# A change to a kernel

A Trainium2 kernel in Tile. Each change is traced through the code before it is run; then its result is given, and at the end why.

## The inputs

From the reference program:

~~~python
D_MODEL = 1024
BATCH = 1
SEQ = 256
DEPTH = 2
GRID_W = 64
CTX_LEN = 256
MIX_WIDTH = D_MODEL
F_WIDTH = D_MODEL // 4
F_GROUPS = 4
F_GROUP_DIM = F_WIDTH // F_GROUPS
ATT_WIDTH = D_MODEL // 2
ATT_HEADS = 4
V_DIM = ATT_WIDTH // ATT_HEADS
QK_DIM = V_DIM // 2
ATT_SCALE = QK_DIM ** -0.5
Q_BLOCK = 128
ROPE_HALF = QK_DIM // 2
ROPE_FREQS = ROPE_HALF // 2
ROPE_BASE = 10000.0
LRU_WIDTH = D_MODEL // 4
LRU_BLOCKS = 4
LRU_BLOCK_DIM = LRU_WIDTH // LRU_BLOCKS
LRU_C = 8.0
CONV_W = 4
CONV_LEFT = (CONV_W - 1) // 2
Q_OFF = F_WIDTH
K_OFF = Q_OFF + ATT_HEADS * 2 * QK_DIM
V_OFF = K_OFF + ATT_HEADS * 2 * QK_DIM
Y_OFF = V_OFF + ATT_WIDTH
R_OFF = Y_OFF + LRU_WIDTH
IN_WIDTH = R_OFF + LRU_WIDTH
N_GROUPS = 4
EXPERTS_PER_GROUP = 8
N_EXPERTS = N_GROUPS * EXPERTS_PER_GROUP
TOP_K = 2
D_EXPERT = D_MODEL // 2
MOE_BLOCK = 256
N_MOD = 6
EPS = 1e-6
kernel_name = 'hybrid_fourier_diffattn_rglru_hmoe_dit'
~~~

The reference program's inputs, by name, type and shape:

~~~text
x: float32 [1, 256, 1024]
c: float32 [1, 1024]
ctx: float32 [1, 256, 1024]
c_ctx: float32 [1024]
w_mod: float32 [2, 1024, 6144]
b_mod: float32 [2, 6144]
norm1_g: float32 [2, 1024]
norm2_g: float32 [2, 1024]
w_in: float32 [2, 1024, 2304]
q_norm_g: float32 [2, 64]
k_norm_g: float32 [2, 64]
lambda_q1: float32 [2, 64]
lambda_k1: float32 [2, 64]
lambda_q2: float32 [2, 64]
lambda_k2: float32 [2, 64]
subln_g: float32 [2, 128]
conv_w: float32 [2, 4, 256]
conv_b: float32 [2, 256]
gate_a_w: float32 [2, 2, 4, 64, 64]
gate_a_b: float32 [2, 2, 256]
gate_x_w: float32 [2, 2, 4, 64, 64]
gate_x_b: float32 [2, 2, 256]
lru_lambda: float32 [2, 2, 256]
w_out: float32 [2, 1024, 1024]
w_group: float32 [2, 1024, 4]
b_group: float32 [2, 4]
w_router: float32 [2, 1024, 32]
b_router: float32 [2, 32]
w1: float32 [2, 32, 1024, 512]
w3: float32 [2, 32, 1024, 512]
w2: float32 [2, 32, 512, 1024]
~~~

## The kernel

This version passes the check below. Parts that the changes do not touch are left out, as marked.

~~~python
import math
from contextlib import ExitStack
import concourse.bass as bass
import concourse.tile as tile
from concourse import mybir
from concourse._compat import with_exitstack
FT = mybir.dt.float32
FR = mybir.dt.float32r
BF = mybir.dt.bfloat16
I32 = mybir.dt.int32
AF = mybir.ActivationFunctionType
OP = mybir.AluOpType
AX = mybir.AxisListType
ET = mybir.EngineType
D = 1024
LAYERS = 2
NE = 32
EPS = 1e-6
CAP = 64
N_S = 22
N_W = 11
RING = 1024
IDENT, SELCOL, IOTA, THR, NEGH, ENDA = 0, 128, 224, 288, 295, 299
UTRI, ONES = 0, 128
DFTD, CT, ST, COS, SIN, ENDB = 0, 256, 768, 1280, 1408, 1536
# ... lines 26 to 53 left out
):
    nc = tc.nc
    dbg = dbg or {}
    V, A, G, PE, SP = nc.vector, nc.scalar, nc.gpsimd, nc.tensor, nc.sync
    pp = ctx.enter_context(tc.tile_pool(name="persist", bufs=1))
    sp = ctx.enter_context(tc.tile_pool(name="slots", bufs=N_S))
    wp = ctx.enter_context(tc.tile_pool(name="work", bufs=N_W))
    tp = ctx.enter_context(tc.tile_pool(name="tiny", bufs=1))
    qp = ctx.enter_context(tc.tile_pool(name="psum", bufs=8, space=bass.MemoryType.PSUM))
    def S(dt=FT):
        return sp.tile([128, 2048], dt, name="s", tag="s")
    def W(dt=FT):
        return wp.tile([128, 512], dt, name="w", tag="w")
    def PS():
        return qp.tile([128, 512], FT, name="ps", tag="ps")
    def tiny(shape, tag, bufs=2, dt=FT):
        return tp.tile(shape, dt, name=tag, tag=tag, bufs=bufs)
    def f(ap):
        return ap.bitcast(FT)
    def v3(ap, b):
        return ap.rearrange("p (a b) -> p a b", b=b)
    def mm(o, l, r, start, stop):
        PE.matmul(o, l, r, start=start, stop=stop)
    def tap(name, ap):
        if name in dbg:
            G.dma_start(dbg[name], ap)
    xres = S(), pp.tile([128, 2 * D], FT, name="xres")
    def xr_(tt, c=slice(0, D)):
        return xres[tt // 2][:, tt % 2 * D + c.start:tt % 2 * D + c.stop]
    ca = pp.tile([128, ENDA], FT, name="ca")
    ch = W()[:, 0:128]
    cv = pp.tile([128, CV_END], FT, name="cv")
# ... lines 86 to 92 left out
    ident = ca[:, IDENT:IDENT + 128]
    negh = ca[:, NEGH:NEGH + 4]
    def cvs(a, n):
        return cv[:, a:a + n]
    def rpow(o, a, n):
        G.tensor_tensor(out=o, in0=a, in1=negh[:, 0:n], op=OP.pow)
# ... lines 99 to 101 left out
    def issue(n):
        while state["issued"] < min(n, len(stream)):
            key, src, kk = stream[state["issued"]]
            t = S()
            dst = t[:, 0:2048].rearrange("p (k f) -> p k f", k=kk)
            for i, one in enumerate(src if isinstance(src, list) else [src]):
                SP.dma_start(dst[:, i * one.shape[1]:(i + 1) * one.shape[1]], one)
            loaded[key] = t
            state["issued"] += 1
    def take(key):
        while key not in loaded:
            issue(state["issued"] + 1)
        t = loaded.pop(key)
        state["used"] += 1
        return t
    def ahead(n):
        issue(min(state["used"] + n, state["lim"]))
    def kp(ap):
        return ap.rearrange("(k p) f -> p k f", p=128)
    def s_mod(l, n):
        for h in range(2):
            stream.append((("mod", l, n, h), kp(w_mod[l, h * 512:(h + 1) * 512, n * 512:(n + 1) * 512]), 4))
    def s_in(l, a, n, name, hs=(0, 1)):
        if n == 512:
            for h in hs:
                stream.append((("in", l, name, h), kp(w_in[l, h * 512:(h + 1) * 512, a:a + 512]), 4))
        else:
            stream.append((("in", l, name, 0), kp(w_in[l, :, a:a + n]), 8))
    def s_out(l):
        for c in range(2):
            cs = slice(c * 512, (c + 1) * 512)
            stream.append((("out", l, c, 0), [kp(w_out[l, 0:256, cs]), kp(w_out[l, 768:1024, cs])], 4))
            stream.append((("out", l, c, 1), kp(w_out[l, 256:768, cs]), 4))
    def s_exp(l, e):
        for h in range(2):
            stream.append((("w1", l, e, h), kp(w1[l, e, h * 512:(h + 1) * 512, :]), 4))
            stream.append((("w3", l, e, h), kp(w3[l, e, h * 512:(h + 1) * 512, :]), 4))
        for h in range(2):
            stream.append((("w2", l, e, h), kp(w2[l, e, h * 256:(h + 1) * 256, :]), 2))
# ... lines 141 to 153 left out
        for _, l, n in plan[name, 0]:
            s_mod(l, n)
    for _, l, n in plan["att", 0]:
# ... lines 157 to 165 left out
        for _, l, n in plan[name, 1]:
            s_mod(l, n)
    for _, l, n in plan["att", 1]:
# ... lines 169 to 174 left out
    A.dma_start(lv[:, 0:512].rearrange("p (l v d) -> p l v d", l=2, v=4),
                lamv[None].to_broadcast([128, 2, 4, 64]))
    bm = pp.tile([128, 512], FT, name="bm")
    A.dma_start(bm, b_rows)
    ps = PS()
    PE.transpose(ps[:, 0:CV_END], ch[0:CV_END, :], ident[0:CV_END, 0:CV_END])
    V.tensor_copy(cv, ps[:, 0:CV_END])
    utri = pp.tile([128, 128], BF, name="utri")
    ones = pp.tile([128, 128], BF, name="ones")
    V.tensor_copy(utri, cu[:, UTRI:UTRI + 128])
    V.tensor_copy(ones, cu[:, ONES:ONES + 128])
    self = pp.tile([128, 3], FR, name="self")
    V.tensor_copy(self[:, 0:2], ca[:, SELCOL:SELCOL + 2])
    V.tensor_copy(self[:, 2:3], cu[:, ONES:ONES + 1])
    cond = pp.tile([128, 8, 32], FT, name="cond")
    V.memset(cond, 0.0)
    A.activation(cond[:, :, 0:2].rearrange("p k c -> p c k"), cvs(CV_C, 16).rearrange("p (c k) -> p c k", c=2), AF.Silu)
    hb = pp.tile([128, 16], FT, name="hb")
    sp4 = pp.tile([128, 8], FT, name="sp4")
    lam = pp.tile([128, 2], FT, name="lam")
    subg = pp.tile([128, 2], FT, name="subg")
    def small_terms():
        V.tensor_scalar(hb, cvs(CV_GA, 16), 0.5, None, op0=OP.mult)
# ... lines 198 to 201 left out
        V.tensor_tensor(out=lb, in0=la, in1=lam8, op=OP.min)
        A.activation(lb, lb, AF.Exp)
        V.tensor_scalar(lc, lb, 2.0, None, op0=OP.add)
# ... lines 205 to 212 left out
        V.tensor_scalar(la, la, 0.0, 4.0, op0=OP.max, op1=OP.mult)
        V.scalar_tensor_tensor(sp4, pol, 8.0, la, op0=OP.mult, op1=OP.add)
# ... lines 215 to 218 left out
        V.reduce_sum(ls, lprv, axis=AX.X)
# ... lines 220 to 227 left out
    ab1 = [pp.tile([128, 2, 8, 2], FT, name=f"ab1_{l}") for l in range(LAYERS)]
    bc = {}
    def bcast(pb, col, parts):
        for j, e in enumerate(parts):
            mm(pb, self[:, col:col + 1].to_broadcast([128, 128]), e, j == 0, j == 1)
    def run(g, n=99):
        for _ in range(n):
            if next(g, run) is run:
                return
    def mod_pe(l, n):
# ... lines 238 to 240 left out
        if n >= 4:
            r = l * 8 + n - 4
            mm(ps[0:32, :], ident[:, r:r + 1].to_broadcast([128, 32]), bm, True, False)
        for k in range(8):
            q = 32 * (k % 4)
# ... lines 246 to 248 left out
        if n < 4:
            e = W()
            A.copy(e, ps)
        else:
            e = W(FR), W(FR)
            A.copy(e[0], ps)
            V.tensor_sub(e[1], ps, f(e[0]))
        yield
        yield from mod_rows(l, n, e, g)
    def mod_chunk(l, n):
        g = mod_pe(l, n)
        run(g, 2)
        return lambda: run(g)
    def mod_vec(l, n):
        t = [take(("mod", l, n, 0)), take(("mod", l, n, 1))]
        g = norm2_row(l, n)
        r = l * 8 + n - 4
        for c in range(2 if l == 0 else 1):
            acc = W()
            V.tensor_scalar(acc, bm, ident[:, r:r + 1], None, op0=OP.mult)
            for k in range(8):
                w = t[k // 4][:, (k % 4) * 512:(k % 4 + 1) * 512]
                V.scalar_tensor_tensor(acc, w, cond[:, k, c:c + 1], acc, op0=OP.mult, op1=OP.add)
                if k % VK == VK - 1:
                    yield
            e = W(FR), W(FR)
            A.copy(e[0], acc)
            yield
            V.tensor_sub(e[1], acc, f(e[0]))
            yield
            pb = PS()
            bcast(pb, 2, e)
            yield
            mod_evac(l, n, c, pb, g)
    def mod_of(spec):
        return mod_pe(*spec[1:]) if spec[0] == 1 else mod_vec(*spec[1:])
    def norm2_row(l, n):
        if n // 2 != 4:
            return None
        g = W()
        A.dma_start(g, norm2_g[l:l + 1, n % 2 * 512:(n % 2 + 1) * 512].to_broadcast([128, 512]))
        return g
    def mod_rows(l, n, e, g):
        if n < 4:
            pc = PS()
            for j in range(4):
                mm(pc[:, 2 * j:2 * j + 96], e[:, j * 128:(j + 1) * 128], ca[:, SELCOL:SELCOL + 96], True, True)
            yield
            which, h = n // 2, n % 2
            dst = ab1[l][:, which, h * 4:(h + 1) * 4, :]
            b = cvs(CV_BM + 16 * l + 8 * which + 4 * h, 4)
            V.tensor_tensor(out=dst, in0=pc[:, 0:8].rearrange("p (a c) -> p a c", c=2),
                            in1=b[:, :, None].to_broadcast([128, 4, 2]), op=OP.add)
            if which == 1:
                g1 = cvs(CV_N1 + 8 * l + 4 * h, 4)
                V.tensor_scalar(dst, dst, 1.0, None, op0=OP.add)
                V.tensor_tensor(out=dst, in0=dst, in1=g1[:, :, None].to_broadcast([128, 4, 2]), op=OP.mult)
            return
        for c in range(2 if l == 0 else 1):
            pb = PS()
            bcast(pb, c, e)
            yield
            mod_evac(l, n, c, pb, g)
            yield
    def mod_evac(l, n, c, src, g):
# ... lines 314 to 323 left out
        else:
            A.copy(dst, src)
    def rstd_of(tts, tag):
        ss = tiny([128, 4], tag + "s", 2)
        rs = tiny([128, 4], tag + "r", 2)
        return ss, rs
    def stats(tt, junk, ss, rs):
        A.activation(junk, xr_(tt), AF.Square, accum_out=ss[:, tt:tt + 1])
        G.tensor_scalar(ss[:, tt:tt + 1], ss[:, tt:tt + 1], 1.0 / D, EPS, op0=OP.mult, op1=OP.add)
        rpow(rs[:, tt:tt + 1], ss[:, tt:tt + 1], 1)
    def norm1(l):
        xn = [S(), S()]
        ss, rs = rstd_of(4, "n1")
        for tt in range(4):
            o = xn[tt // 2][:, (tt % 2) * D:(tt % 2 + 1) * D]
            stats(tt, o, ss, rs)
            V.tensor_scalar(o, xr_(tt), rs[:, tt:tt + 1], None, op0=OP.mult)
        return xn
    def xpose(xn, d):
        ps = PS()
        for tt in range(4):
            a = (tt % 2) * D + d * 128
            PE.transpose(ps[:, tt * 128:(tt + 1) * 128], xn[tt // 2][:, a:a + 128], ident)
        return ps
    def hmake(l, src, d, hh, hl):
        t = W()
        for c in range(2):
            cs = slice((1 - c) * 256, (2 - c) * 256)
            A.activation(t[:, cs], src[:, cs], AF.Identity, bias=ab1[l][:, 0, d, c:c + 1], scale=ab1[l][:, 1, d, c:c + 1])
        o = slice((d % 4) * 512, (d % 4 + 1) * 512)
        V.tensor_copy(hh[d // 4][:, o], t)
        V.tensor_sub(hl[d // 4][:, o], t, f(hh[d // 4][:, o]))
    def split(src, n=512):
        wh, wl = W(FR), W(FR)
        A.copy(wh[:, 0:n], src)
        G.tensor_sub(wl[:, 0:n], src, f(wh[:, 0:n]))
        return wh, wl
    def win(l, name, n, hh, hl, outs):
        per = 4 if n == 512 else 8
        t, ws = [None], {}
        def prep(k):
            if k in ws or k > 7:
                return
            if k % per == 0:
# ... lines 368 to 372 left out
            else:
                w = W(FR)
                ws[k] = w[:, 0:n], w[:, n:2 * n]
                A.copy(ws[k][0], src)
                G.tensor_sub(ws[k][1], src, f(ws[k][0]))
        def step(k, part=None):
            prep(k)
            wh, wl = ws[k]
            a = hh[k // 4][:, (k % 4) * 512:(k % 4 + 1) * 512]
            b = hl[k // 4][:, (k % 4) * 512:(k % 4 + 1) * 512]
            for o, first, i, ts in outs[slice(*part) if part else slice(0, 4)]:
                cs = slice(i * 128, (i + 1) * 128)
                if first:
                    mm(o, wh[:, cs], a[:, ts], k == 0, False)
# ... lines 387 to 394 left out
    def mixer(l):
        last = l == LAYERS - 1
        tok = slice(256, 512) if last else slice(0, 512)
        qts = (2, 3) if last else (0, 1, 2, 3)
        nt = len(qts)
        tw, t0 = nt * 128, qts[0]
        def halves(dt=FT):
            if not last:
                return S(dt), S(dt)
            t = S(dt)
            return t[:, 0:D], t[:, D:2 * D]
        def qsl(ap, tt):
            return v3(ap, tw)[:, :, (tt - t0) * 128:(tt - t0 + 1) * 128]
# ... lines 408 to 411 left out
        def rope_tables(i):
            for j in range(2):
                V.tensor_mul(cg[:, i, j], cb[:, COS + j * 64:COS + (j + 1) * 64], qkg[:, i])
                gsw = qkg[:, i].rearrange("p (h s e) -> p h s e", h=2, s=2)
                sn = cb[:, SIN + j * 64:SIN + (j + 1) * 64].rearrange("p (h s e) -> p h s e", h=2, s=2)
                so = sg[:, i, j].rearrange("p (h s e) -> p h s e", h=2, s=2)
                for s in range(2):
                    V.tensor_mul(so[:, :, s], sn[:, :, s], gsw[:, :, 1 - s])
        xn = norm1(l)
        hh, hl = [S(FR), S(FR)], [S(FR), S(FR)]
        if l == 0:
            px = [xpose(xn, d) for d in range(4)]
            xt = S()
            for d in range(4, 8):
                ps = xpose(xn, d)
                (V.tensor_copy if d % 2 else A.copy)(xt[:, (d - 4) * 512:(d - 3) * 512], ps)
            mod_chunk(0, 2)()
            mod_chunk(0, 0)()
        else:
            px = {d: xpose(xn, d) for d in range(2)}
        py = [PS(), PS()]
        pr = [PS(), PS()]
        pf = [None, None]
        ry = win(l, "ry", 512, hh, hl,
                 [(py[0][:, tok], True, 0, tok), (py[1][:, tok], True, 1, tok),
                  (pr[0], True, 2, slice(0, 512)), (pr[1], True, 3, slice(0, 512))])
        A.dma_start(qkg, qk_g[l:l + 1].to_broadcast([128, 2, 64]))
        ry.prep(0)
        fouts = []
        fw = win(l, "f", 256, hh, hl, fouts)
        for d in range(8):
            hmake(l, px[d] if l or d < 4 else xt[:, (d - 4) * 512:(d - 3) * 512], d, hh, hl)
            if l and d < 6:
                px[d + 2] = xpose(xn, d + 2)
            if d == 0:
                pf = [PS(), PS()]
                fouts += [(pf[j][:, tok], True, j, tok) for j in range(2)]
            fw.prep(d)
            if d == 0:
# ... lines 451 to 469 left out
        def conv(h):
            u = pr[h].rearrange("p (s t) -> p s t", s=2)
            o = xr[:, h * 512:(h + 1) * 512].rearrange("p (s t) -> p s t", s=2)
            cw = CV_CW + 8 * l + h
            V.tensor_scalar(o, u, cvs(cw + 2, 1), cvs(CV_CB + 2 * l + h, 1), op0=OP.mult, op1=OP.add)
            V.scalar_tensor_tensor(o[:, :, 1:], u[:, :, :-1], cvs(cw, 1), o[:, :, 1:], op0=OP.mult, op1=OP.add)
            V.scalar_tensor_tensor(o[:, :, :-1], u[:, :, 1:], cvs(cw + 4, 1), o[:, :, :-1], op0=OP.mult, op1=OP.add)
            V.scalar_tensor_tensor(o[:, :, :-2], u[:, :, 2:], cvs(cw + 6, 1), o[:, :, :-2], op0=OP.mult, op1=OP.add)
        def conv_gelu(h):
            y2 = W()
            A.activation(y2[:, tok], py[h][:, tok], AF.Square)
            conv(h)
            yield
            yo = yg[:, h * 512:(h + 1) * 512]
            V.tensor_scalar(y2[:, tok], y2[:, tok], 0.044715, 1.0, op0=OP.mult, op1=OP.add)
            V.tensor_mul(y2[:, tok], y2[:, tok], py[h][:, tok])
            yield
            A.activation(y2[:, tok], y2[:, tok], AF.Tanh, scale=math.sqrt(2.0 / math.pi))
            yield
            V.scalar_tensor_tensor(yo[:, tok], y2[:, tok], 1.0, py[h][:, tok], op0=OP.add, op1=OP.mult)
        ufz = S()
        uf = ufz[:, 0:512], ufz[:, 512:D]
        for j in range(2):
            A.copy(uf[j][:, tok], pf[j][:, tok])
        lru = {}
        def lru_load(h):
            gw = W()
            A.dma_start(gw.rearrange("p (g d o) -> p g d o", g=2, d=2), gates[l, h])
            lru[h] = gw
        def lru_gates(h, d):
            if d == 0:
                lru[h] = S(), S(), lru[h]
            s1, s2, gw = lru[h]
            la, lg = s1[:, d * 512:(d + 1) * 512], s1[:, 1024 + d * 512:1024 + (d + 1) * 512]
            lq, u = s2[:, d * 512:(d + 1) * 512], s2[:, 1024 + d * 512:1024 + (d + 1) * 512]
            xh = xr[:, h * 512:(h + 1) * 512]
            pa, pi = PS(), PS()
            mm(pa, gw[:, d * 128:(d + 1) * 128], xh, True, True)
            mm(pi, gw[:, 256 + d * 128:256 + (d + 1) * 128], xh, True, True)
            yield
            idx = l * 4 + d * 2 + h
            A.activation(lq, pa, AF.Tanh, bias=hb[:, idx:idx + 1], scale=0.5)
            A.activation(u, pi, AF.Tanh, bias=hb[:, 8 + idx:9 + idx], scale=0.5)
            yield
# ... lines 514 to 521 left out
        def lru_rest(h):
            s1, s2, _ = lru.pop(h)
            A.activation(s2[:, 0:1024], s2[:, 0:1024], AF.Sqrt)
            yield
            V.scalar_tensor_tensor(s1[:, 1024:2048], s2[:, 0:1024], 0.5, s1[:, 1024:2048], op0=OP.mult, op1=OP.mult)
            yield
            fwd, bwd = s2[:, 0:512], s2[:, 512:1024]
            V.tensor_tensor_scan(fwd, s1[:, 0:512], s1[:, 1024:1536], 0.0, op0=OP.mult, op1=OP.add)
            for c0, first in ((512, 0.0), (768, bwd[:, 0:1])):
                c = slice(c0, c0 + 256)
                V.tensor_tensor_scan(s2[:, c][:, ::-1], s1[:, c][:, ::-1], s1[:, 1024 + c0:1280 + c0][:, ::-1], first,
                                     op0=OP.mult, op1=OP.add)
            yield
# ... lines 535 to 540 left out
        def parts_of(i, t):
            o = slice(i * tw, (i + 1) * tw)
            A.copy(mixh[1][:, o], t[:, tok])
            yield
            G.tensor_sub(mixl[1][:, o], t[:, tok], f(mixh[1][:, o]))
        def qk_post(i, tt, ps):
# ... lines 547 to 560 left out
            V.tensor_mul(rs, rs, t)
            V.tensor_tensor(out=v3(kn, 64), in0=pv, in1=rs[:, :, None].to_broadcast([128, 8, 64]), op=OP.mult)
            if tt < 2:
                V.tensor_tensor(out=v3(kn, 64), in0=v3(kn, 64), in1=qkg[:, i][:, None, :].to_broadcast([128, 8, 64]), op=OP.mult)
                o = kn
            else:
                o, t2 = W(), W()
                V.tensor_tensor(out=v3(o, 64), in0=v3(kn, 64), in1=cg[:, i, tt - 2][:, None, :].to_broadcast([128, 8, 64]), op=OP.mult)
                kv = kn.rearrange("p (a h s e) -> p a h s e", a=8, h=2, s=2)
                tv = t2.rearrange("p (a h s e) -> p a h s e", a=8, h=2, s=2)
                sv = sg[:, i, tt - 2].rearrange("p (h s e) -> p h s e", h=2, s=2)
                for s in range(2):
                    V.tensor_tensor(out=tv[:, :, :, s], in0=kv[:, :, :, 1 - s],
                                    in1=sv[:, None, :, s].to_broadcast([128, 8, 2, 16]), op=OP.mult)
                V.tensor_add(o, o, t2)
            yield
            yield
            qk_transpose(i, tt, o)
        def qk_transpose(i, tt, o):
            pt = PS()
            for h in range(4):
                PE.transpose(pt[:, h * 128:(h + 1) * 128], o[:, h * 128:(h + 1) * 128], ident)
            if i == 1:
                A.copy(v3(kt, 512)[:, :, tt * 128:(tt + 1) * 128], v3(pt, 128))
            else:
                for m in range(2):
                    r = slice(64 * m, 64 * m + 64)
                    (A.copy if m else V.tensor_copy)(qsl(qz[m], tt)[r], v3(pt, 128)[r])
        def four_a(tt):
            pz = PS()
            for j in range(2):
                mm(pz[:, j * 256:(j + 1) * 256], uf[j][:, tt * 128:(tt + 1) * 128], cb[:, DFTD:DFTD + 256], True, True)
            yield
            A.copy(zz[:, (tt - t0) * 512:(tt - t0 + 1) * 512], pz)
        active, slow = [], []
        def advance():
            for gs in (active, slow):
                for g in list(gs):
                    if next(g, run) is run:
                        gs.remove(g)
# ... lines 601 to 619 left out
        class Step:
            def __init__(self, qt, h):
                self.qt, self.h, self.nk = qt, h, 256 if qt < 2 else 512
            def scores(self):
                nk, h, qt = self.nk, self.h, self.qt
                q = slice(h * tw + (qt - t0) * 128, h * tw + (qt - t0 + 1) * 128)
                self.ps = []
                self.mx = tiny([128, 2], "mx", 4)
                for m in range(2):
                    ps = PS()
                    mm(ps[:, 0:nk], qz[m][:, q], kt[:, h * 512:h * 512 + nk], True, True)
                    self.ps.append(ps)
                    V.reduce_max(self.mx[:, m:m + 1], ps[:, 0:nk], axis=AX.X)
                V.tensor_scalar(self.mx, self.mx, -0.125, None, op0=OP.mult)
            def exps(self):
                self.p = [W(), W()]
                self.rr = tiny([128, 2], "rr", 4)
                for m in range(2):
                    A.activation(self.p[m][:, 0:self.nk], self.ps[m][:, 0:self.nk], AF.Exp, bias=self.mx[:, m:m + 1],
                                 scale=0.125, accum_out=self.rr[:, m:m + 1])
            def mix(self):
                nk, p, rr, h = self.nk, self.p, self.rr, self.h
                if h == 0:
                    ir[self.qt] = tiny([128, 4], "ir", 4)
                cc = tiny([128, 2], "cc", 4)
                V.reciprocal(cc, rr)
                V.tensor_copy(ir[self.qt][:, h:h + 1], cc[:, 0:1])
                V.scalar_tensor_tensor(cc[:, 1:2], cc[:, 1:2], lam[:, l:l + 1], rr[:, 0:1], op0=OP.mult, op1=OP.mult)
                V.scalar_tensor_tensor(p[0][:, 0:nk], p[1][:, 0:nk], cc[:, 1:2], p[0][:, 0:nk], op0=OP.mult, op1=OP.add)
            def turn(self):
                nk, p = self.nk, self.p
                pt = PS()
                for t in range(nk // 128):
                    PE.transpose(pt[:, t * 128:(t + 1) * 128], p[0][:, t * 128:(t + 1) * 128], ident)
                A.copy(p[1][:, 0:nk], pt[:, 0:nk])
            def av(self):
                h, n = self.h, self.nk // 128
                if h == 0:
                    po[self.qt] = PS()
                for t in range(n):
                    mm(po[self.qt][:, h * 128:(h + 1) * 128], self.p[1][:, t * 128:(t + 1) * 128],
                       vt[:, t * 512 + h * 128:t * 512 + (h + 1) * 128], t == 0, t == n - 1)
        def att_rms(qt):
            p, i = po[qt], ir[qt]
            sq = W()
            A.activation(sq, p, AF.Square)
            ss = tiny([128, 4], "as", 2)
            V.reduce_sum(ss, v3(sq, 128), axis=AX.X)
            V.tensor_mul(ss, ss, i)
            V.tensor_mul(ss, ss, i)
            V.tensor_scalar(ss, ss, 1.0 / 128, EPS, op0=OP.mult, op1=OP.add)
            fs = tiny([128, 4], "af", 2)
            rpow(fs, ss, 4)
            return sq, fs
        def att_norm(qt, sq, fs):
            V.tensor_mul(fs, fs, ir[qt])
            V.tensor_tensor(out=v3(sq, 128), in0=v3(po[qt], 128), in1=fs[:, :, None].to_broadcast([128, 4, 128]), op=OP.mult)
        def att_out(qt, sq):
            pt = PS()
            for h in range(4):
                PE.transpose(pt[:, h * 128:(h + 1) * 128], sq[:, h * 128:(h + 1) * 128], ident)
            t = W()
            A.activation(t, pt, AF.Identity, scale=subg[:, l:l + 1])
            tap(f"att{l}{qt}", t)
            oh, ol = qsl(mixh[0], qt), qsl(mixl[0], qt)
            V.tensor_copy(oh, v3(t, 128))
            G.tensor_sub(ol, v3(t, 128), f(oh))
# ... lines 687 to 694 left out
        qouts, vouts = [], []
        qw, vw = win(l, "q", 512, hh, hl, qouts), win(l, "v", 512, hh, hl, vouts)
        def phase(w, name, start, then=None):
            mods = dict(zip(AT[name][l], plan[name, l]))
# ... lines 699 to 721 left out
            while active:
                advance()
        kw = win(l, "k", 512, hh, hl, kouts)
        kw.prep(0)
        kw.prep(1)
        phase(kw, "k", lambda k: [conv_gelu(k)] if k < 2 else [], qw)
        pq += [PS() for _ in range(nt)]
        qouts += [(pq[i], False, tt, None) for i, tt in enumerate(qts)]
        phase(qw, "q", lambda k: [qk_post(1, k, pk[k])] if k < 4 else [], vw)
        pv_ += [PS() for _ in range(4)]
        vouts += [(pv_[tt], False, tt, None) for tt in range(4)]
        zz = ufz[:, D:2 * D] if last else S()
        phase(vw, "v", lambda k: ([qk_post(0, qts[k], pq[k])] if k < nt else []) +
              ([four_a(qts[k - 8 + nt])] if 8 - nt <= k else []))
        steps[0].mix()
        for tt in range(4):
            (A.copy if tt % 2 else V.tensor_copy)(vt[:, tt * 512:(tt + 1) * 512], pv_[tt])
        tap(f"kt{l}", kt)
        tap(f"qz{l}", qz[0])
        tap(f"vt{l}", vt)
        mixh, mixl = halves(FR), halves(FR)
        todo = [[] for _ in range(n + 1)]
        def at(i, fn, *a):
            todo[i].append(lambda: fn(*a))
        def mods(i):
            g = mod_of(plan["att", l][i])
            next(g)
            ahead(LOOK_ATT)
            yield
            yield from g
# ... lines 752 to 764 left out
        for j in range(1, n):
# ... lines 766 to 785 left out
            advance()
        while active or slow:
            advance()
        def ends():
            steps[-2].av()
            steps[-1].turn()
            yield
            steps[-1].av()
            e = att_rms(qts[-1])
            yield
            att_norm(qts[-1], *e)
            yield
            att_out(qts[-1], e[0])
        return mixh, mixl, raw, pre, ends()
    def proj_prep(l, mixh, mixl, raw, pre, ends):
        tts = (2, 3) if l == LAYERS - 1 else (0, 1, 2, 3)
        nt = len(tts)
        r = {"tts": tts, "nt": nt}
        wg = W()
        G.memset(wg[:, 288:352], 0.0)
        A.dma_start(wg[:, 0:288].rearrange("p (k f) -> p k f", f=36), kp(w_gr[l]))
        bg = tiny([128, 36], "bg", 1)
        A.dma_start(bg, b_gr[l:l + 1].to_broadcast([128, 36]))
        s1h, s1l = [], []
        ss = tiny([128, 4, 2], "n2s", 2)
        rs = tiny([128, 4], "n2r", 2)
        def square(i, c):
            j = W()
            A.activation(j, xr_(tts[i], slice(c * 512, (c + 1) * 512)), AF.Square, accum_out=ss[:, i, c:c + 1])
        def gsl(i, c):
            a = (D if tts[i] < 2 else 0) + c * 512
            return slice(a, a + 512)
        def prods(p, i, kk, wh, wl):
            a = slice((kk % 4 * nt + i) * 128, (kk % 4 * nt + i + 1) * 128)
            b = 1 - kk // 4
            mm(p, mixh[b][:, a], wh, kk == 0, False)
            mm(p, mixl[b][:, a], wh, False, False)
            mm(p, mixh[b][:, a], wl, False, kk == 7)
        def src(c, kk):
            return raw[c][kk // 4][:, kk % 4 * 512:(kk % 4 + 1) * 512]
        ws = dict(enumerate(pre))
        pw = [PS() for _ in range(nt)]
        for kk in range(8):
            for j in range(2, min(kk + 3, 8)):
                if j >= kk and j not in ws:
                    ws[j] = split(src(0, j))
            o = slice(kk % 4 * 512, (kk % 4 + 1) * 512)
            if kk % 4 == 0:
                s1h.append(S(FR))
                s1l.append(S(FR))
            A.copy(s1h[kk // 4][:, o], src(1, kk))
            V.tensor_sub(s1l[kk // 4][:, o], src(1, kk), f(s1h[kk // 4][:, o]))
            wh, wl = ws[kk]
            for i in range(nt):
                prods(pw[i], i, kk, wh, wl)
            run(ends, 1)
        for i, tt in enumerate(tts):
            t_ = W()
            V.tensor_tensor(out=t_, in0=pw[i], in1=bc[0][:, gsl(i, 0)], op=OP.mult)
            G.tensor_add(xr_(tt, slice(0, 512)), xr_(tt, slice(0, 512)), t_)
            square(i, 0)
        hh, hl = [], []
        buf = S()
        pl = PS()
        def stage_a(i, p):
            premul(i, 0)
            x = xr_(tts[i], slice(512, D))
            t_ = W()
            V.tensor_tensor(out=t_, in0=p, in1=bc[0][:, gsl(i, 1)], op=OP.mult)
            V.tensor_add(x, x, t_)
            square(i, 1)
        def premul(i, c):
            t = buf[:, i % 2 * D + c * 512:i % 2 * D + (c + 1) * 512]
            V.tensor_mul(t, xr_(tts[i], slice(c * 512, (c + 1) * 512)), bc[2][:, gsl(i, c)])
        def stage_b(i):
            t = buf[:, i % 2 * D:(i % 2 + 1) * D]
            premul(i, 1)
            V.tensor_add(rs[:, i:i + 1], ss[:, i, 0:1], ss[:, i, 1:2])
            V.tensor_scalar(rs[:, i:i + 1], rs[:, i:i + 1], 1.0 / D, EPS, op0=OP.mult, op1=OP.add)
            rpow(rs[:, i:i + 1], rs[:, i:i + 1], 1)
            for c in range(2):
                tc_ = t[:, c * 512:(c + 1) * 512]
                V.scalar_tensor_tensor(tc_, tc_, rs[:, i:i + 1], bc[1][:, gsl(i, c)], op0=OP.mult, op1=OP.add)
        def stage_c(i):
            t = buf[:, i % 2 * D:(i % 2 + 1) * D]
            tT = [W(), W()]
            for b in range(2):
                pt = PS()
                for k in range(4):
                    a = (b * 4 + k) * 128
                    PE.transpose(pt[:, k * 128:(k + 1) * 128], t[:, a:a + 128], ident)
                A.copy(tT[b], pt)
            for k in range(8):
                mm(pl[:, i * 96:(i + 1) * 96], tT[k // 4][:, k % 4 * 128:(k % 4 + 1) * 128], wg[:, k * 36:k * 36 + 96],
                   k == 0, k == 7)
            tap(f"h2_{l}{tts[i]}", t)
        def stage_d(i):
            o = slice(i % 2 * D, (i % 2 + 1) * D)
            if i % 2 == 0:
                hh.append(S(FR))
                hl.append(S(FR))
            A.copy(hh[i // 2][:, o], buf[:, o])
            G.tensor_sub(hl[i // 2][:, o], buf[:, o], f(hh[i // 2][:, o]))
        for i in range(nt):
            p = PS()
            for kk in range(8):
                if i and kk == 6 and i < nt - 1:
                    stage_c(i - 1)
                    stage_d(i - 1)
                o = slice(kk % 4 * 512, (kk % 4 + 1) * 512)
                prods(p, i, kk, s1h[kk // 4][:, o], s1l[kk // 4][:, o])
            if i == nt - 1:
# ... lines 898 to 903 left out
        stage_d(nt - 1)
        r["hh"], r["hl"] = hh, hl
        scr, sat = [W()], [0]
        def scratch(*shape):
            n = math.prod(shape)
            if sat[0] + n > 512:
                scr.append(W())
                sat[0] = 0
            v = scr[-1][:, sat[0]:sat[0] + n]
            sat[0] += n
            if len(shape) == 3:
                return v.rearrange("p (a b c) -> p a b c", a=shape[0], b=shape[1])
            return v.rearrange("p (a b) -> p a b", a=shape[0]) if len(shape) == 2 else v
        lg = scratch(nt, 36)
        V.tensor_tensor(out=lg, in0=pl[:, 0:nt * 96].rearrange("p (t f) -> p t f", f=96)[:, :, 0:36],
                        in1=bg[:, None, :].to_broadcast([128, nt, 36]), op=OP.add)
        gl = lg[:, :, 0:4]
        c1 = [scratch(nt) for i in range(8)]
        def b3(a, n):
            return a[:, :, None].to_broadcast([128, nt, n])
        t4 = ca[:, IOTA:IOTA + 4][:, ::-1][:, None, :].to_broadcast([128, nt, 4])
        t32 = ca[:, IOTA:IOTA + 32][:, ::-1][:, None, :].to_broadcast([128, nt, 32])
        g4 = scratch(nt, 4)
        g5 = scratch(nt, 4)
        V.reduce_max(c1[0], gl, axis=AX.X)
        V.tensor_tensor(out=g4, in0=gl, in1=b3(c1[0], 4), op=OP.is_equal)
        V.tensor_tensor(out=g4, in0=g4, in1=t4, op=OP.mult)
        V.reduce_max(c1[1], g4, axis=AX.X)
        V.tensor_tensor(out=g4, in0=g4, in1=b3(c1[1], 4), op=OP.is_equal)
        V.tensor_scalar(g4, g4, 1e30, -1e30, op0=OP.mult, op1=OP.add)
        em = scratch(nt, 32)
        V.tensor_tensor(out=em.rearrange("p t (g e) -> p t g e", g=4), in0=lg[:, :, 4:36].rearrange("p t (g e) -> p t g e", g=4),
                        in1=g4[:, :, :, None].to_broadcast([128, nt, 4, 8]), op=OP.add)
        oh = [scratch(nt, 32) for i in range(2)]
        for i in range(2):
            m = c1[2 + i]
            V.reduce_max(m, em, axis=AX.X)
            V.tensor_tensor(out=oh[i], in0=em, in1=b3(m, 32), op=OP.is_equal)
            V.tensor_tensor(out=oh[i], in0=oh[i], in1=t32, op=OP.mult)
            V.reduce_max(c1[4], oh[i], axis=AX.X)
            V.tensor_tensor(out=oh[i], in0=oh[i], in1=b3(c1[4], 32), op=OP.is_equal)
            if i == 0:
                V.scalar_tensor_tensor(em, oh[0], -2e30, em, op0=OP.mult, op1=OP.add)
        mb = wp.tile([128, nt, 32], BF, name="w", tag="w")
# ... lines 948 to 959 left out
        V.scalar_tensor_tensor(rm3[:, :, :, 2], prv[:, :, :, 0], 1.0, mbv[:, :, :, 0], op0=OP.add, op1=OP.mult)
        wt = tiny([128, nt, 32], "wt", 1)
        wb = tiny([128, nt, 32, 3], "wb", 1, BF)
        nbi = tiny([1, 32], "nbi", 1, I32)
        def late():
# ... lines 965 to 970 left out
            nb = scratch(32, 7)[0:1]
            V.tensor_tensor(out=nb, in0=cnt[:, :, None].to_broadcast([1, 32, 7]),
                            in1=ca[0:1, THR:THR + 7][:, None, :].to_broadcast([1, 32, 7]), op=OP.is_gt)
            nbs = scratch(32)[0:1]
            V.reduce_sum(nbs, nb, axis=AX.X)
# ... lines 976 to 981 left out
            V.tensor_mul(c1[7], c1[6], c1[5])
            V.tensor_tensor(out=wt, in0=oh[0], in1=b3(c1[6], 32), op=OP.mult)
            V.tensor_tensor(out=em, in0=oh[1], in1=b3(c1[7], 32), op=OP.mult)
            V.tensor_add(wt, wt, em)
            V.tensor_copy(em, wt)
            for i in range(3):
                V.tensor_copy(wb[:, :, :, i], em)
                if i < 2:
                    V.tensor_tensor(out=em, in0=em, in1=wb[:, :, :, i], op=OP.subtract)
            tap(f"wt{l}", wt)
        r.update(rm3=rm3, wt=wt, wb=wb, nbi=nbi, late=late)
        return r
    def moe(l, r, n_exp=NE):
        tts, nt, hh, hl = r["tts"], r["nt"], r["hh"], r["hl"]
        g2 = bc[3]
        iota = ca[:, IOTA:IOTA + 64]
        def hsl(t, i, d):
            return t[i // 2][:, (i % 2) * D + d * 128:(i % 2) * D + (d + 1) * 128]
        ohs, xts, wss, ots = {}, {}, {}, {}
        def onehot(g):
            o = tp.tile([128, 4, 2, 3, 64], FR, name="oh", tag="oh", bufs=1)
            for i in range(nt):
                V.tensor_tensor(
                    out=o[:, i].rearrange("p a b s -> p (a b) s"),
                    in0=iota[:, None, :].to_broadcast([128, 6, 64]),
                    in1=r["rm3"][:, i, 2 * g:2 * g + 2, :].rearrange("p a b -> p (a b)")[:, :, None].to_broadcast([128, 6, 64]),
                    op=OP.is_equal)
            ohs[g] = o
        def gather(g):
            o = ohs[g]
            xt = S()
            for dd in range(4):
                ps = PS()
                for j in range(2):
                    d = 2 * dd + j
                    n = 0
                    for i in range(nt):
                        for t in (hh, hl):
                            mm(ps[:, j * 256:(j + 1) * 256], hsl(t, i, d), o[:, i, :, 0:2].rearrange("p a b s -> p a (b s)"),
                               n == 0, n == 2 * nt - 1)
                            n += 1
                (V.tensor_copy if dd % 2 else A.copy)(xt[:, dd * 512:(dd + 1) * 512], ps)
            xts[g] = xt
            slot_weights(g)
        def slot_weights(g):
            o = ohs[g]
            ob = wp.tile([128, 4, 256], BF, name="w", tag="w")
            for i in range(nt):
                A.copy(ob[:, i].rearrange("p (a s) -> p a s", a=2), f(o[:, i, :, 0:2].rearrange("p a b s -> p a (b s)")))
            pw = PS()
            for pr in range(2):
# ... lines 1033 to 1037 left out
            for q in range(2):
                rr = slice(64 * q, 64 * q + 64)
                V.reduce_sum(ws[rr, :], pw[rr, 0:16].rearrange("p (a b) -> p a b", b=8)[:, :, 3 * q:3 * q + 3], axis=AX.X)
            wss[g] = ws
        def onehot_t(p):
            o = ohs[p // 2]
            res = []
            for q in range(2):
                pt = PS()
                for i in range(nt):
                    src = o[:, i, p % 2].rearrange("p b s -> p (b s)")[:, 64 * q:64 * q + 128]
                    PE.transpose(pt[:, i * 128:(i + 1) * 128], f(src), ident)
                t = W(FR)
                (V.tensor_copy if q else A.copy)(t[:, 0:nt * 128], pt[:, 0:nt * 128])
                res.append(t)
            ots[p] = res
        def up(e, xcol, wa, wb_, ps):
            a = 64 * (e % 2)
            for k in range(8):
                s = slice((k % 4) * 512, (k % 4 + 1) * 512)
                mm(ps[a:a + 64, :], xcol(k), wa[k // 4][:, s], k == 0, k == 7)
                mm(ps[64 - a:128 - a, :], xcol(k), wb_[k // 4][:, s], k == 0, k == 7)
            return ps
        def act(e, ps, ws, sh):
            a = 64 * (e % 2)
            A.activation(sh[a:a + 64, :], ps[a:a + 64, :], AF.Silu)
            V.scalar_tensor_tensor(sh[a:a + 64, :], sh[a:a + 64, :], ws, ps[64 - a:128 - a, :], op0=OP.mult, op1=OP.mult)
        def hid_t(e, sh, pt):
            a = 64 * (e % 2)
            for k in range(4):
                PE.transpose(pt[:, k * 64:(k + 1) * 64], sh[a:a + 64, k * 128:(k + 1) * 128], ident[a:a + 64, a:a + 64])
            ht = tiny([128, 256], "ht", 1)
            A.copy(ht, pt[:, 0:256])
            return ht
        def down(ht, wd, o0, o1):
            for k in range(4):
                for h, o in enumerate((o0, o1)):
                    s = (k % 2) * 1024 + h * 512
                    mm(o, ht[:, k * 64:(k + 1) * 64], wd[k // 2][:, s:s + 512], k == 0, k == 3)
        def parts(ps):
            yh, yl = W(FR), W(FR)
            A.copy(yh, ps)
            V.tensor_sub(yl, ps, f(yh))
            return yh, yl
        def combine(ot, ys, end=False):
            for n in range(2 * nt):
                h, i = (n % 2, n // 2) if end else (n // nt, n % nt)
                tt = tts[i]
                ps = PS()
                for j, y in enumerate(ys[h]):
                    mm(ps, ot[h][:, i * 128:(i + 1) * 128], y, j == 0, j == 1)
                c = slice(h * 512, (h + 1) * 512)
                gg = (D if tt < 2 else 0) + h * 512
                t = W()
                V.tensor_tensor(out=t, in0=ps, in1=g2[:, gg:gg + 512], op=OP.mult)
                (V if end and h else G).tensor_add(xr_(tt, c), xr_(tt, c), t)
                if end and h and l == LAYERS - 1:
                    SP.dma_start(out[i * 128:(i + 1) * 128], xr_(tt))
        def overflow(e, wa, wb_, wd):
            v = nc.values_load(r["nbi"][0:1, e:e + 1], min_val=0, max_val=nt * 128 // CAP - 1)
            with tc.If(v > 0):
                rc = tiny([128, 4], "rc", 1)
                V.tensor_copy(rc[:, 0:nt], r["rm3"][:, :, e // 2, e % 2])
                with tc.For_i(0, v, 1):
                    o, ot, y0, y1 = [W(FR) for _ in range(4)]
                    s0, s1 = W(), W()
                    pa, pb, pd = PS(), PS(), PS()
                    V.tensor_scalar(rc[:, 0:nt], rc[:, 0:nt], -float(CAP), None, op0=OP.add)
                    for i in range(nt):
                        V.tensor_tensor(out=o[:, i * 128:(i + 1) * 128].rearrange("p (b s) -> p b s", b=2),
                                        in0=iota[:, None, :].to_broadcast([128, 2, 64]),
                                        in1=rc[:, i:i + 1][:, :, None].to_broadcast([128, 2, 64]), op=OP.is_equal)
                    n = 0
                    for i in range(nt):
                        for t in (hh, hl):
                            for h in range(2):
                                c = (i % 2) * D + h * 512
                                mm((pa, pd)[h], o[:, i * 128:(i + 1) * 128], t[i // 2][:, c:c + 512],
                                   n == 0, n == 2 * nt - 1)
                            n += 1
                    A.copy(s0[0:64, :], pa[0:64, :])
                    V.tensor_copy(s0[64:128, :], pd[64:128, :])
                    for i in range(nt):
                        PE.transpose(pb[:, i * 128:(i + 1) * 128], f(o[:, i * 128:(i + 1) * 128]), ident)
                    for k in range(4):
                        PE.transpose(pd[:, k * 128:(k + 1) * 128], s0[:, k * 128:(k + 1) * 128], ident)
                    A.copy(s1, pd)
                    V.tensor_copy(ot[:, 0:nt * 128], pb[:, 0:nt * 128])
                    up(0, lambda k: s1[:, (k % 4) * 128 + (k // 4) * 64:(k % 4) * 128 + (k // 4 + 1) * 64], wa, wb_, pa)
                    A.activation(s0[0:64, :], pa[0:64, :], AF.Silu)
                    V.tensor_mul(s0[0:64, :], s0[0:64, :], pa[64:128, :])
                    for k in range(4):
                        PE.transpose(pb[:, k * 64:(k + 1) * 64], s0[0:64, k * 128:(k + 1) * 128], ident[0:64, 0:64])
                    A.copy(s1[:, 0:256], pb[:, 0:256])
                    down(s1, wd, pa[0:64, :], pa[64:128, :])
                    for h, y in enumerate((y0, y1)):
                        a = 64 * h
                        A.copy(y[a:a + 64, :], pa[a:a + 64, :])
                        V.tensor_sub(y[64 - a:128 - a, :], pa[a:a + 64, :], f(y[a:a + 64, :]))
                    for n in range(2 * nt):
                        h, i = n // nt, n % nt
                        tt, p, t = tts[i], (pb, pd, pa)[n % 3], (s0, s1)[n % 2]
                        mm(p, ot[:, i * 128:(i + 1) * 128], (y0, y1)[h], True, True)
                        c = slice(h * 512, (h + 1) * 512)
                        gg = (D if tt < 2 else 0) + h * 512
                        V.scalar_tensor_tensor(t, p, r["wt"][:, i, e:e + 1], g2[:, gg:gg + 512], op0=OP.mult, op1=OP.mult)
                        (V if n >= 2 * nt - 2 or n == nt else G).tensor_add(xr_(tt, c), xr_(tt, c), t)
        onehot(0)
        r["late"]()
        gather(0)
        prev = None
        for p in range(n_exp // 2):
            sh = W()
            for q in range(2):
                e = 2 * p + q
                g = e // 4
                wt_ = {}
                for key in ("w1", "w3", "w1", "w3", "w2", "w2"):
                    h = len(wt_.get(key, []))
                    wt_.setdefault(key, []).append(take((key, l, e, h)))
                xt = xts[g]
                ph = up(e, lambda k: xt[:, k * 256 + (e % 4) * 64:k * 256 + (e % 4 + 1) * 64], wt_["w1"], wt_["w3"], PS())
                a = 64 * (e % 2)
                act(e, ph, wss[g][a:a + 64, (e % 4) // 2:(e % 4) // 2 + 1], sh)
                if q == 0:
                    if prev is not None:
                        combine(*prev)
                    if e % 4 == 2:
                        onehot_t(p)
                        if e + 2 < n_exp:
                            onehot(g + 1)
                else:
                    px, py = PS(), PS()
                    down(ht, wd, px[0:64, :], py[64:128, :])
                overflow(e, wt_["w1"], wt_["w3"], wt_["w2"])
                if q:
                    ahead(LOOK[l])
                ht, wd = hid_t(e, sh, PS()), wt_["w2"]
            if p % 2 == 0:
                onehot_t(p)
            elif e + 1 < n_exp:
                gather(g + 1)
            down(ht, wd, px[64:128, :], py[0:64, :])
            ahead(LOOK[l])
            prev = (ots.pop(p), [parts(px), parts(py)])
        combine(*prev, True)
    VK = 2
    LOOK, LOOK_MIX, LOOK_ATT = (12, 15), 5, 5
    FIRST = 12, 15
    AT = {'k': ((3, 4), (3, 5)), 'q': ((4, 5), (4, 5)), 'v': ((4, 6), (4, 6)), 'att': ([3, 7, 8, 9, 10, 12, 13], [1, 1, 2, 3]), 'four': ([4, 6, 6, 7], [2, 4, 3, 3]), 'lru': ([1, 3, 5, 5, 6, 9], [2, 2, 5, 0, 1, 4])}
    state["lim"] = first_1 + 5
    for l in range(LAYERS):
        bc.clear()
        with tc.manual_schedule():
            mix = mixer(l)
            r = proj_prep(l, *mix)
# ... lines 1194 to 1198 left out
def constants(np):
# ... lines 1200 to 1213 left out
    for g in range(2):
        s = slice(g * 64, g * 64 + 64)
        b[s, DFTD + g * 64:DFTD + g * 64 + 64] = np.cos(ang)
        b[s, DFTD + 128 + g * 64:DFTD + 128 + g * 64 + 64] = np.sin(ang)
# ... lines 1218 to 1223 left out
    for k in range(2):
        tok = k * 128 + i
        for h, pos in enumerate((tok // 64, tok % 64)):
            an = (pos.astype(np.float32)[:, None] * freqs).astype(np.float64)
            for s in range(2):
# ... lines 1229 to 1232 left out
_OUTS = [((256, 1024), "float32")]
def arrays_of(inputs):
# ... lines 1235 to 1244 left out
    gates = np.zeros((2, 2, 128, 2, 2, 128), np.float32)
    for q, name in enumerate(("gate_a_w", "gate_x_w")):
        for b in range(4):
            s = slice(b % 2 * 64, b % 2 * 64 + 64)
            gates[:, b // 2, s, q, :, s] = g[name][:, :, b].transpose(0, 2, 1, 3)
    return {
# ... lines 1251 to 1258 left out
def kernel(**inputs):
# ... lines 1260 to 1264 left out
    for name, a in arrays_of(inputs).items():
        a = np.ascontiguousarray(a)
        arrays[f"in_{name}"] = a
        args.append(nc.dram_tensor(f"in_{name}", a.shape, mybir.dt.from_np(a.dtype), kind="ExternalInput").ap())
    for i, (shape, dtype) in enumerate(_OUTS):
        args.append(nc.dram_tensor(f"out_{i}", shape, mybir.dt.from_np(np.dtype(dtype)), kind="ExternalOutput").ap())
    with tile.TileContext(nc) as tc:
        tile_backbone(tc, *args)
    r = run_bass_kernel_spmd(nc, [arrays], core_ids=[0])
    return r.results[0]["out_0"].reshape(1, 256, 1024)
~~~

## The check

Each version is built for the chip and then run in the instruction-level simulator with its race detector on. The run must end, and the outputs must be finite and agree with the reference within bounds. A version can fail by a data race, a semaphore race, a deadlock, NaN or inf, wrong values, a read of memory that it has not written, or a refusal by the build. The simulator fills memory that was never written with NaN and refuses most reads of bytes that still belong to an earlier tile. Tile gives a tile its slot at its first write; tiles of one tag take their slots in the order in which the code first writes them, while other ready work may be reordered; a deadlock over slots is found when the kernel is built.

## Change 1, to the kernel above

~~~diff
--- before.py
+++ after.py
@@ -1093,55 +1093,59 @@
                 (V if end and h else G).tensor_add(xr_(tt, c), xr_(tt, c), t)
                 if end and h and l == LAYERS - 1:
                     SP.dma_start(out[i * 128:(i + 1) * 128], xr_(tt))
+        def block(e, rc, wa, wb_, wd):
+            o, ot, y0, y1 = [W(FR) for _ in range(4)]
+            s0, s1 = W(), W()
+            pa, pb, pd = PS(), PS(), PS()
+            V.tensor_scalar(rc[:, 0:nt], rc[:, 0:nt], -float(CAP), None, op0=OP.add)
+            for i in range(nt):
+                V.tensor_tensor(out=o[:, i * 128:(i + 1) * 128].rearrange("p (b s) -> p b s", b=2),
+                                in0=iota[:, None, :].to_broadcast([128, 2, 64]),
+                                in1=rc[:, i:i + 1][:, :, None].to_broadcast([128, 2, 64]), op=OP.is_equal)
+            n = 0
+            for i in range(nt):
+                for t in (hh, hl):
+                    for h in range(2):
+                        c = (i % 2) * D + h * 512
+                        mm((pa, pd)[h], o[:, i * 128:(i + 1) * 128], t[i // 2][:, c:c + 512],
+                           n == 0, n == 2 * nt - 1)
+                    n += 1
+            A.copy(s0[0:64, :], pa[0:64, :])
+            V.tensor_copy(s0[64:128, :], pd[64:128, :])
+            for i in range(nt):
+                PE.transpose(pb[:, i * 128:(i + 1) * 128], f(o[:, i * 128:(i + 1) * 128]), ident)
+            for k in range(4):
+                PE.transpose(pd[:, k * 128:(k + 1) * 128], s0[:, k * 128:(k + 1) * 128], ident)
+            A.copy(s1, pd)
+            V.tensor_copy(ot[:, 0:nt * 128], pb[:, 0:nt * 128])
+            up(0, lambda k: s1[:, (k % 4) * 128 + (k // 4) * 64:(k % 4) * 128 + (k // 4 + 1) * 64], wa, wb_, pa)
+            A.activation(s0[0:64, :], pa[0:64, :], AF.Silu)
+            V.tensor_mul(s0[0:64, :], s0[0:64, :], pa[64:128, :])
+            for k in range(4):
+                PE.transpose(pb[:, k * 64:(k + 1) * 64], s0[0:64, k * 128:(k + 1) * 128], ident[0:64, 0:64])
+            A.copy(s1[:, 0:256], pb[:, 0:256])
+            down(s1, wd, pa[0:64, :], pa[64:128, :])
+            for h, y in enumerate((y0, y1)):
+                a = 64 * h
+                A.copy(y[a:a + 64, :], pa[a:a + 64, :])
+                V.tensor_sub(y[64 - a:128 - a, :], pa[a:a + 64, :], f(y[a:a + 64, :]))
+            for n in range(2 * nt):
+                h, i = n // nt, n % nt
+                tt, p, t = tts[i], (pb, pd, pa)[n % 3], (s0, s1)[n % 2]
+                mm(p, ot[:, i * 128:(i + 1) * 128], (y0, y1)[h], True, True)
+                c = slice(h * 512, (h + 1) * 512)
+                gg = (D if tt < 2 else 0) + h * 512
+                V.scalar_tensor_tensor(t, p, r["wt"][:, i, e:e + 1], g2[:, gg:gg + 512], op0=OP.mult, op1=OP.mult)
+                (V if n >= 2 * nt - 2 or n == nt else G).tensor_add(xr_(tt, c), xr_(tt, c), t)
         def overflow(e, wa, wb_, wd):
             v = nc.values_load(r["nbi"][0:1, e:e + 1], min_val=0, max_val=nt * 128 // CAP - 1)
             with tc.If(v > 0):
                 rc = tiny([128, 4], "rc", 1)
                 V.tensor_copy(rc[:, 0:nt], r["rm3"][:, :, e // 2, e % 2])
-                with tc.For_i(0, v, 1):
-                    o, ot, y0, y1 = [W(FR) for _ in range(4)]
-                    s0, s1 = W(), W()
-                    pa, pb, pd = PS(), PS(), PS()
-                    V.tensor_scalar(rc[:, 0:nt], rc[:, 0:nt], -float(CAP), None, op0=OP.add)
-                    for i in range(nt):
-                        V.tensor_tensor(out=o[:, i * 128:(i + 1) * 128].rearrange("p (b s) -> p b s", b=2),
-                                        in0=iota[:, None, :].to_broadcast([128, 2, 64]),
-                                        in1=rc[:, i:i + 1][:, :, None].to_broadcast([128, 2, 64]), op=OP.is_equal)
-                    n = 0
-                    for i in range(nt):
-                        for t in (hh, hl):
-                            for h in range(2):
-                                c = (i % 2) * D + h * 512
-                                mm((pa, pd)[h], o[:, i * 128:(i + 1) * 128], t[i // 2][:, c:c + 512],
-                                   n == 0, n == 2 * nt - 1)
-                            n += 1
-                    A.copy(s0[0:64, :], pa[0:64, :])
-                    V.tensor_copy(s0[64:128, :], pd[64:128, :])
-                    for i in range(nt):
-                        PE.transpose(pb[:, i * 128:(i + 1) * 128], f(o[:, i * 128:(i + 1) * 128]), ident)
-                    for k in range(4):
-                        PE.transpose(pd[:, k * 128:(k + 1) * 128], s0[:, k * 128:(k + 1) * 128], ident)
-                    A.copy(s1, pd)
-                    V.tensor_copy(ot[:, 0:nt * 128], pb[:, 0:nt * 128])
-                    up(0, lambda k: s1[:, (k % 4) * 128 + (k // 4) * 64:(k % 4) * 128 + (k // 4 + 1) * 64], wa, wb_, pa)
-                    A.activation(s0[0:64, :], pa[0:64, :], AF.Silu)
-                    V.tensor_mul(s0[0:64, :], s0[0:64, :], pa[64:128, :])
-                    for k in range(4):
-                        PE.transpose(pb[:, k * 64:(k + 1) * 64], s0[0:64, k * 128:(k + 1) * 128], ident[0:64, 0:64])
-                    A.copy(s1[:, 0:256], pb[:, 0:256])
-                    down(s1, wd, pa[0:64, :], pa[64:128, :])
-                    for h, y in enumerate((y0, y1)):
-                        a = 64 * h
-                        A.copy(y[a:a + 64, :], pa[a:a + 64, :])
-                        V.tensor_sub(y[64 - a:128 - a, :], pa[a:a + 64, :], f(y[a:a + 64, :]))
-                    for n in range(2 * nt):
-                        h, i = n // nt, n % nt
-                        tt, p, t = tts[i], (pb, pd, pa)[n % 3], (s0, s1)[n % 2]
-                        mm(p, ot[:, i * 128:(i + 1) * 128], (y0, y1)[h], True, True)
-                        c = slice(h * 512, (h + 1) * 512)
-                        gg = (D if tt < 2 else 0) + h * 512
-                        V.scalar_tensor_tensor(t, p, r["wt"][:, i, e:e + 1], g2[:, gg:gg + 512], op0=OP.mult, op1=OP.mult)
-                        (V if n >= 2 * nt - 2 or n == nt else G).tensor_add(xr_(tt, c), xr_(tt, c), t)
+                block(e, rc, wa, wb_, wd)
+                with tc.If(v > 1):
+                    with tc.For_i(1, v, 1):
+                        block(e, rc, wa, wb_, wd)
         onehot(0)
         r["late"]()
         gather(0)
~~~

### Trace

1. The diff, in order.
 - Hunk part a adds `def block(e, rc, wa, wb_, wd)`. It holds the former loop body: six tiles of tag "w" (N_W = 11), three of tag "ps" (8 banks), `rc`, `hh`, `hl`, `r["wt"]`, `g2`, `xres`.
 - Part b removes that body from `with tc.For_i(0, v, 1):` in `overflow`.
 - Part c adds a direct `block(e, rc, wa, wb_, wd)` under `tc.If(v > 0)`.
 - Part d adds `with tc.If(v > 1):` around `with tc.For_i(1, v, 1):`, whose body is a second `block(...)`.

2. Names in the moved body. It reads `e`, `rc`, `wa`, `wb_`, `wd`, which are now parameters, passed in the same order at both calls. `nt`, `tts`, `hh`, `hl`, `iota`, `g2`, `r`, `ident`, `up`, `down` and `xr_` come from the enclosing `moe` or the kernel function. `n` is set by `n = 0` inside and then rebound by `for n in range(2 * nt)`. The lambda passed to `up` reads `s1`, a local of `block`, and `up` calls it at once. A line by line comparison of removed and added bodies finds no changed index. Every name is bound.

3. Trip count. `nbi` holds extra blocks per expert, bounded by `max_val=nt * 128 // CAP - 1`, which is 7 for nt = 4 and 3 for nt = 2.
 - v = 0: nothing runs, as before.
 - v = 1: the direct call runs once and the inner If is skipped; one block, as before.
 - v = 2: the direct call plus i = 1; two blocks.
 - v = 4: the direct call plus i = 1, 2, 3; four blocks.
 - v = 7: the direct call plus i = 1..6; seven blocks.
 The body uses no loop index, so starting at 1 shifts nothing. The loop is entered only with v at least 2, so no zero-trip or negative range runs.

4. Does the slot window still advance by 64 each time? `V.tensor_copy(rc[:, 0:nt], r["rm3"]...)` writes the copied ranks once. Each block starts with `V.tensor_scalar(rc[:, 0:nt], rc[:, 0:nt], -float(CAP), ...)`. The direct block sees rank − 64, the first loop trip rank − 128, the last trip for v = 7 rank − 448. The old loop gave the same sequence. `rc` is tag "rc" with one buffer, allocated once per overflow outside both calls, and it survives from the direct block into the loop. This carries a value over the back edge exactly as the old loop did. `is_equal` against `iota` picks the same tokens.

5. Slots of tag "w": can twelve tiles per overflow exceed 11?
 - At p odd, q = 0: `combine(*prev)` has consumed the four `parts` tiles and the two of `ots`. `sh` is live (1), and `onehot_t(p)` has made 2. That is 3.
 - The direct block adds `o, ot, y0, y1, s0, s1`: 9 of 11.
 - The second call wants six more. The last readers of the first six are, for `o`, the transposes into `pb`, and for the others the final `mm(p, ot..., (y0, y1)[h], ...)` and `tensor_add(..., t)` on `s0`/`s1`, all traced before `tc.If(v > 1)`. None is held past the direct block, so their releases depend only on earlier instructions. The peak on the program path is 9, not 15.
 - At p odd, q = 1: `sh` plus two of `ots` again, and `ht` is a tiny tile; 9.
 - At p even: `sh` only; 7.
 Temporary tiles of `combine` end with their adds, before the If. `rm3` is allocated in unprinted lines; if it sat in "w" it would add at most one long-lived slot, 10 of 11. No cyclic wait appears: the second six wait on the first block, and nothing in the first block waits on the second.

6. PSUM. At q = 1, `px, py` are live over `overflow`, since `down(ht, wd, px[64:128, :], py[0:64, :])` follows. `ph` ended in `act`. So 2 banks plus `pa, pb, pd` make 5. The second call adds 3 more: 8 even if the first three were not yet freed. Banks suffice. Inside the block, `pa` and `pd` gather groups lie in different banks, and `down(s1, wd, pa[0:64, :], pa[64:128, :])` interleaves two groups in different quadrants of one bank. The Trainium skill calls groups in different quadrants of one bank independent. The direct call therefore accumulates as the loop body did, and `px[0:64]` already holds a completed group in another bank.

7. Unwritten reads in the direct block, where no earlier trip can have filled anything. `s0` is written on 0:64 from `pa` and on 64:128 from `pd` before its transposes. `s1` is written whole by `A.copy(s1, pd)`. `pb` is read on `0:nt * 128` after nt transposes of 128 columns, then on 0:256 after four of 64. For h = 0, `y0[0:64]` and `y0[64:128]` are both written; for h = 1, `y1[64:128]` and `y1[0:64]`. `ot` is read only inside 0:nt*128; for nt = 2 that is 256 columns. `o` likewise. The block depended on no earlier trip apart from `rc` and the sums in `xr_`, both written before it, so the first execution is complete.

8. What goes with the old loop entry and exit? The former body was followed by the wait of all engines at the loop's exit, and for v = 1 that is gone. Are direct accesses now ordered with their surroundings?
 - Before: `combine` adds into `xr_` on G, and the direct block adds into the same region on V or G. Both name the `xres` tiles, whose access history Tile tracks, so the cross-engine wait is generated.
 - Between calls: the last adds of the direct block are on V for n ≥ 2*nt − 2 and n = nt, the others on G. The loop body adds to the same slices by the same engine for the same n, and `rc` is written by V and read by V. Tiles again carry the dependency.
 - Same-engine V sequences (`rc` then `is_equal`) need waits, since the Trainium skill warns that the Vector DRAIN does not make a same-engine read after a write safe; these are tile dependencies within one region.
 - No DMA or manual semaphore is added.

9. Does the nested branch unbalance semaphores? The body under `tc.If(v > 1)` may be skipped, and later instructions then read `xr_`, `wd` and slots it would have touched. The outer If already had this form, containing a V copy and a whole loop that may be skipped. The nested one asks the builder for the same reconciliation one level deeper. The printed lines show no limit against nesting, and `v` is one value used in three comparisons. How the builder reconciles a doubly nested skip is not shown and cannot be settled here.

10. Operands. All engines and dtypes are as before: G touches only `xr_` and `t` in SBUF, and each VectorE instruction has at most one PSUM tensor (`tensor_mul(s0, s0, pa[64:128])`, `tensor_sub(y, pa, f(y))`). In `tensor_sub(y[64 - a:...], pa[a:...], f(y[a:...]))` one input is PSUM, so there is no pair of SBUF inputs in different quadrants.

11. Weighing. The change peels the first iteration; counts, window offsets, slots (9 or 10 of 11) and banks (at most 8) all close. The riskiest new access is the second call's six "w" tiles, closed by the first block's last `tensor_add(xr_(tt, c), xr_(tt, c), t)` preceding `tc.If(v > 1)`. What remains is the builder's treatment of an If inside an If around a loop. The forecast is a pass.

Verdict before the run: it passes the check (chance of passing: 77 in 100).

### Result

The version deadlocked.

~~~text
DeadlockException: Deadlock detected!
Tile w_2811 (needed by I-2808, BassTileConditionalBlock from kernel.py::1142) is waiting for a slot of tag 'w' (without tag= or offset=, a tile's tag is its name) of pool 'work' (bufs=11); only 1 of that tag's slots is held (by w_2774), but this control-flow block can't start until as many are free as its body uses.
If the tiles on a line above must be live at the same time, raise bufs= for their tag or give some of them another tag.
  line 1275, in kernel: with tile.TileContext(nc) as tc:
~~~

## Trying a fix

The message says that the block at line 1142, which counts back to `with tc.If(v > 0):`, waits for tag 'w'. One of 11 slots is held, by w_2774, presumably `sh`, and the block starts only when as many are free as its body uses. That body now allocates `o, ot, y0, y1, s0, s1` twice, in the direct `block(...)` and in the one under `tc.If(v > 1)`: 12 tiles against 10 free. Step 5 counted a peak of 9 by letting the second six follow the first; the entry demand counts both. The added direct call set it off. With the pool's 11 slots and the tiles outside the If as they are, a repair must bring the body to 8 or fewer, since `onehot_t` tiles leave 8 at odd `p`. Sharing six tiles gives 6; sharing `pa, pb, pd` likewise cuts six PSUM tiles to three.

~~~diff
--- before.py
+++ after.py
@@ -1094,8 +1094,6 @@
                 if end and h and l == LAYERS - 1:
                     SP.dma_start(out[i * 128:(i + 1) * 128], xr_(tt))
-        def block(e, rc, wa, wb_, wd):
-            o, ot, y0, y1 = [W(FR) for _ in range(4)]
-            s0, s1 = W(), W()
-            pa, pb, pd = PS(), PS(), PS()
+        def block(e, rc, bufs, wa, wb_, wd):
+            o, ot, y0, y1, s0, s1, pa, pb, pd = bufs
             V.tensor_scalar(rc[:, 0:nt], rc[:, 0:nt], -float(CAP), None, op0=OP.add)
             for i in range(nt):
@@ -1143,8 +1141,9 @@
                 rc = tiny([128, 4], "rc", 1)
                 V.tensor_copy(rc[:, 0:nt], r["rm3"][:, :, e // 2, e % 2])
-                block(e, rc, wa, wb_, wd)
+                bufs = [W(FR) for _ in range(4)] + [W(), W(), PS(), PS(), PS()]
+                block(e, rc, bufs, wa, wb_, wd)
                 with tc.If(v > 1):
                     with tc.For_i(1, v, 1):
-                        block(e, rc, wa, wb_, wd)
+                        block(e, rc, bufs, wa, wb_, wd)
         onehot(0)
         r["late"]()
~~~

The outer block now uses six "w" tiles, as the original loop did, so the worst case is three held plus six, 9 of 11. PSUM is `px`, `py` and three more, 5 of 8. The tiles live across the inner If and the loop, as `rc` already does, and each block writes every region before reading it. The remaining risk is the doubly nested If, whose lowering the deadlock may have hidden; tracing it did finish. Chance of passing: 83 in 100.

The patched version passed the check.

The run confirms that six shared "w" tiles let the outer If be scheduled, that the nested If and loop build, and that the outputs are right in the simulator. The printed lines do not show whether the inputs make `v` exceed 0 or 1, so they do not show that the direct block or the loop ran. The patched version was not run on a chip. The patch cures the fault for the check and keeps the peeled first block. Sharing `pa, pb, pd` was not tested alone, so its need is unproven. It gives up separate buffers for the two calls.

## Why change 1 failed

The rule comes from the message: a control-flow block "can't start until as many are free as its body uses". The outer If is scheduled as one unit, so all tiles of a tag allocated under it count together, nested blocks included. The message gives no number for that demand. Ten slots were free and did not suffice, so it was above ten, which the sum of twelve explains and a peak of six inside the If does not. Before the change one allocation of the body's tiles, inside the loop, served every trip.

On a chip. The build stops while the instructions are being ordered, so no program exists and nothing reaches a chip.

The trace in hindsight. Step 5 went wrong. It asked whether twelve tiles could exceed 11, then answered that "None is held past the direct block, so their releases depend only on earlier instructions. The peak on the program path is 9, not 15." That assumes that slots freed inside the If count for a later part of the same If when the block asks to start.

Step 9 left nested branches unsettled, and the patched version, which keeps the nested If, passed. Step 11 closed the slots as "9 or 10 of 11" and named the second six tiles as the riskiest access, closed by program order. That order does not lower what the block needs at its start. Step 6 also tracked live banks, though its worst figure of eight already summed both calls with `px` and `py`.

To carry over. When a body that allocates tiles is duplicated inside one Tile If, sum the tiles of each tag over the whole If, nested loops included, and, where tiles outside hold slots of that tag, compare that sum with the tag's bufs less the slots held outside. Do not rely on reuse between the copies to let the block start: here it did not bring the demand down to the ten free slots.
